# A change to a kernel

A Trainium2 kernel in raw Bass. Each change is traced through the code before it is run; then its result is given, and at the end why.

## The inputs

From the reference program:

~~~python
D_MODEL = 2048
BATCH = 1
SEQ = 256
DEPTH = 2
CHUNK = 64
Q_BLOCK = 128
N_MIXERS = 2
N_MLA_LAYERS = (DEPTH + 1) // 2
N_FOX_LAYERS = DEPTH // 2
MLA_HEADS = 16
MLA_Q_LORA = 512
MLA_KV_LORA = 512
MLA_NOPE_DIM = 128
MLA_ROPE_DIM = 64
MLA_V_DIM = 128
ROPE_THETA = 10000.0
FOX_HEADS = 16
FOX_HEAD_DIM = D_MODEL // FOX_HEADS
D_FF = -(-8 * D_MODEL // (3 * 256)) * 256
DEEPNORM_ALPHA = (2 * DEPTH) ** 0.25
DEEPNORM_BETA = (8 * DEPTH) ** -0.25
LN_EPS = 1e-5
RMS_EPS = 1e-6
kernel_name = "hybrid_mla_fox_deepnorm_adaln_trunk"
~~~

The reference program's inputs, by name, type and shape:

~~~text
x: float32 [1, 256, 2048]
c: float32 [1, 2048]
positions: int32 [1, 256]
ada_w: float32 [2, 2048, 12288]
ada_b: float32 [2, 12288]
ln1_g: float32 [2, 2048]
ln1_b: float32 [2, 2048]
ln2_g: float32 [2, 2048]
ln2_b: float32 [2, 2048]
ffn_w1: float32 [2, 2048, 5632]
ffn_w3: float32 [2, 2048, 5632]
ffn_w2: float32 [2, 5632, 2048]
mla_w_down: float32 [1, 2048, 1088]
mla_q_norm: float32 [1, 512]
mla_w_uq: float32 [1, 512, 3072]
mla_kv_norm: float32 [1, 512]
mla_w_uk: float32 [1, 512, 2048]
mla_w_uv: float32 [1, 512, 2048]
mla_w_o: float32 [1, 2048, 2048]
fox_w_in: float32 [1, 2048, 6160]
fox_b_f: float32 [1, 16]
fox_w_o: float32 [1, 2048, 2048]
~~~

## The kernel

This version passes the check below. Parts that the changes do not touch are left out, as marked.

~~~python
from contextlib import ExitStack
import numpy as np
import concourse.bass as bass
from concourse import mybir
F32 = mybir.dt.float32
F32R = mybir.dt.float32r
I32 = mybir.dt.int32
ALU = mybir.AluOpType
ACT = mybir.ActivationFunctionType
P = 128
D = 2048
S = 256
T = S // P
KC = D // P
LAYERS = 2
CHUNK = 64
H = 16
DH = 128
LORA = 512
LC = LORA // P
ROPE = 64
RH = ROPE // 2
QH = DH + ROPE
ROPE_THETA = 10000.0
D_FF = -(-8 * D // (3 * 256)) * 256
ALPHA = (2 * LAYERS) ** 0.25
LN_EPS = 1e-5
RMS_EPS = 1e-6
MLA_SCALE = QH ** -0.5
FOX_SCALE = DH ** -0.5
MASKED = -1e30
NB = 512
UC = 2
UNIT = UC * NB
RING = 4
MODS = 6
SH_A, SC_A, G_A, SH_F, SC_F, G_F = range(MODS)
FF_PASSES = [6, 5]
assert sum(FF_PASSES) * NB == D_FF
U_CHUNKS = max(FF_PASSES) * NB // P
GROUPS = 4
HG = H // GROUPS
QB = HG * QH // 2
DOWN = 2 * LORA + ROPE
DOWN_SLOTS = 3
MLA_GROUP = 2 * 2 + 2 + 2
FOX_GROUP = 3 * KC // UC
PROJ = (GROUPS * MLA_GROUP, GROUPS * FOX_GROUP)
GROUP_UNITS = (MLA_GROUP, FOX_GROUP)
TICKS = H + 3
PAIRS = KC // UC
FIRST_OUT = 2 * PAIRS - 2
SPLIT = 4
OUT_PIECES = 4
FOX_F = PAIRS + 1
FOX_CUM = 2 * PAIRS + 3
ADA_HEAD = 2 * KC
ADA_ORDER = ([(0, q, c) for c in range(KC) for q in (SC_A, SH_A)]
             + [(l, q, c) for l, q in ((0, G_A), (0, SC_F), (0, SH_F), (0, G_F), (1, SC_A), (1, SH_A),
                                       (1, G_A), (1, SC_F), (1, SH_F), (1, G_F)) for c in range(KC)])
ADA_WIDE_UNTIL = 54
ADA_GATE_UNTIL = 64
def ada_slots():
    slots = []
    for n in range(len(ADA_ORDER)):
        if n < ADA_HEAD:
            slots.append(n % 7)
        elif n < ADA_WIDE_UNTIL:
            slots.append((2, 0, 1, 7, 8)[(n - ADA_HEAD) % 5])
        elif n < ADA_GATE_UNTIL:
            slots.append((2, 0, 1)[(n - ADA_WIDE_UNTIL) % 3])
        else:
            slots.append(n % 2)
    return slots
ADA_SLOT = ada_slots()
def ada_loads(n):
    return sum(s == ADA_SLOT[n] for s in ADA_SLOT[:n + 1])
def ada_slot_free(n):
    return max((m + 1 for m in range(n) if ADA_SLOT[m] == ADA_SLOT[n]), default=0)
def ada_last(slot):
    return 1 + max(n for n, s in enumerate(ADA_SLOT) if s == slot)
def ada_end(layer, part):
    return 1 + max(n for n, (l, q, c) in enumerate(ADA_ORDER) if (l, q) == (layer, part))
class Place:
    def __init__(self):
        self.unit = self.pe = self.block = self.turn = self.turn_act = self.step = self.ada = 0
        self.gate = self.halves = self.norm = 0
def pair_uses(block, pair):
    return (block + 1 - pair) // 2
def tick_gaps(layer, i):
    if i < H - HG:
        return (1, 1, 0, 0) if layer == 0 else (2, 2, 2, 0)
    if i < TICKS - 1:
        return 1, 1, 0, 0
    return 1, 0, 0, 1
def gate_parts(i):
    return {TICKS - 3: ((0, 4),), TICKS - 2: ((1, 5),), TICKS - 1: ((2, 6), (3, 4))}.get(i, ())
def out_unit(m):
    j, b = divmod(m, 2)
    return b, j
def two_pi_parts():
    left, parts = 2 * np.pi, []
    for _ in range(4):
        e = int(np.floor(np.log2(left)))
        piece = np.floor(left / 2.0 ** (e - 7)) * 2.0 ** (e - 7)
        parts.append(float(piece))
        left -= piece
    return parts + [float(np.float32(left))]
def trunk(nc, A, out):
    x_d = A["x"][0].rearrange("(t p) d -> p t d", p=P)
    out_d = out[0].rearrange("(t p) d -> p t d", p=P)
    base = -(-nc.sbuf_base // 32) * 32
    at = [base]
    def place_at(name, shape, dt, offset):
        return nc.alloc_sbuf_tensor_at(name, shape, dt, offset=offset)
    def new(name, shape, dt=F32):
        here = at[0]
        at[0] += -(-int(np.prod(shape[1:])) * 4 // 32) * 32
        return place_at(name, shape, dt, here)
    KB = 1024
    a0 = at[0]
    hT_hi = new("hT_hi", [P, KC, S], F32R)
    hT_lo = new("hT_lo", [P, KC, S], F32R)
    h32 = place_at("h32", [P, KC, S], F32, a0)
    down_w = place_at("down_w", [P, DOWN_SLOTS, DOWN], F32, a0 + 16 * KB)
    ada_wide = place_at("ada_wide", [P, 2, 2 * D], F32, a0)[:, :, D:2 * D]
    b0 = at[0]
    at[0] += 48 * KB
    ada_head = place_at("ada_head", [P, 4, D], F32, b0)
    qlT_hi = place_at("qlT_hi", [P, LC, S], F32R, b0)
    qlT_lo = place_at("qlT_lo", [P, LC, S], F32R, b0 + 4 * KB)
    kvT_hi = place_at("kvT_hi", [P, LC, S], F32R, b0 + 8 * KB)
    kvT_lo = place_at("kvT_lo", [P, LC, S], F32R, b0 + 12 * KB)
    mla_q = place_at("mla_q", [P, 2, T, HG * QH], F32, b0 + 16 * KB)
    kpe = place_at("kpe", [P, T, 2, P], F32, b0 + 44 * KB)
    cos = place_at("cos", [P, T, 2, RH], F32, b0 + 46 * KB)
    sin = place_at("sin", [P, T, 2, RH], F32, b0 + 46 * KB + KB // 2)
    mla_k = place_at("mla_k", [P, 2, T, NB], F32, b0 + 28 * KB)
    mla_v = place_at("mla_v", [P, 2, T, NB], F32, b0 + 36 * KB)
    lat = place_at("lat", [P, 2, T, LORA], F32, b0 + 36 * KB)
    early_o_hi = place_at("early_o_hi", [P, H - HG, S], F32R, b0)
    early_o_lo = place_at("early_o_lo", [P, H - HG, S], F32R, b0 + 12 * KB)
    fox_q = place_at("fox_q", [P, 2, T, NB], F32, b0 + 24 * KB)
    fox_k = place_at("fox_k", [P, 2, T, NB], F32, b0 + 32 * KB)
    fox_v = place_at("fox_v", [P, 2, T, NB], F32, b0 + 40 * KB)
    uT_hi = place_at("uT_hi", [P, U_CHUNKS, S], F32R, b0)
    uT_lo = place_at("uT_lo", [P, U_CHUNKS, S], F32R, b0 + 24 * KB)
    sums = place_at("sums", [P, T, NB], F32, b0 + 44 * KB)
    assert 24 + 4 * FF_PASSES[-1] <= 44
    c0 = at[0]
    ln_bc = new("ln_bc", [P, 2, D])
    qkT = place_at("qkT", [P, 2, 2 * S], F32, c0)
    qpT = place_at("qpT", [P, 2, S], F32, c0 + 4 * KB)
    kpT = place_at("kpT", [P, 2, S], F32, c0 + 6 * KB)
    p_sb = place_at("p_sb", [P, 2, 3 * P], F32, c0 + 8 * KB)
    pT = place_at("pT", [P, 2, 3 * P], F32, c0 + 11 * KB)
    ang = place_at("ang", [P, 6, T, RH], F32, c0 + 14 * KB)
    squares = place_at("squares", [P, 4, LORA], F32, c0)
    silu = place_at("silu", [P, T, NB], F32, c0)
    u = place_at("u", [P, T, NB], F32, c0 + 4 * KB)
# ... lines 161 to 169 left out
    rope_t = place_at("rope_t", [P, 4, T * HG * RH], F32, d0)
    ident = new("ident", [P, P])
    tri = new("tri", [P, S])
    mla_mask = new("mla_mask", [P, 3 * P])
    fox_mask = new("fox_mask", [P, 3 * P])
# ... lines 175 to 205 left out
    def ada_buffer(n):
        if ADA_SLOT[n] < 2:
            return ada_w[:, ADA_SLOT[n], :]
        if ADA_SLOT[n] == 2:
            return gate[:, :]
        if ADA_SLOT[n] >= 7:
            return ada_wide[:, ADA_SLOT[n] - 7, :]
        return ada_head[:, ADA_SLOT[n] - 3, :]
    def o_chunk(layer, h):
        if layer == 0 or h >= H - HG:
            return hT_hi[:, h, :], hT_lo[:, h, :]
        return early_o_hi[:, h, :], early_o_lo[:, h, :]
    with ExitStack() as ctx:
        ps = ctx.enter_context(nc.psum_tensor("ps", [P, 8, NB], F32))
        def sem(name):
            return ctx.enter_context(nc.semaphore(name))
# ... lines 222 to 246 left out
        dve_step = sem("dve_step")
        angles = sem("angles")
        sincos = sem("sincos")
# ... lines 250 to 289 left out
        def flat(tile):
            return tile[:, :, :].rearrange("p c s -> p (c s)")
        def unit_width(layer, k):
            return QB if layer == 0 and k % MLA_GROUP < 4 else NB
# ... lines 294 to 307 left out
            def load(source):
                s = pl.unit % RING
                if pl.unit >= RING:
                    sp.wait_ge(lo_ready, pl.unit - RING + 1)
                sp.dma_start(raw[:, s, 0:source.shape[-1]], source).then_inc(raw_in[s], 16)
                pl.unit += 1
            def load_ln(k, names, layer, wait, value):
                sp.wait_ge(wait, value)
                for j, name in enumerate(names):
                    sp.dma_start(ln_bc[:, j, :], A[name][layer].partition_broadcast(P)
                                 ).then_inc(ln_in, 16)
            def load_out(layer, w):
                for m in range(2 * PAIRS):
                    b, j = out_unit(m)
                    load(w[b * PAIRS + j])
                for n in range(2 * PAIRS, 4 * PAIRS):
                    if n == 2 * PAIRS + RING:
                        load_ln(2 * layer, ("ln1_g", "ln1_b"), layer, o_lo, H * (layer + 1))
                    load(w[n])
# ... lines 327 to 365 left out
        def _(pool):
            def load_ada(n):
                l, q, c = ADA_ORDER[n]
                if ada_slot_free(n):
                    pool.wait_ge(ada_done, ada_slot_free(n))
                if ADA_SLOT[n] >= 7 and not ada_slot_free(n):
                    pool.wait_ge(down_used, KC)
                pool.dma_start(ada_buffer(n), A["ada_w"][l, q, c]).then_inc(ada_in[ADA_SLOT[n]], 16)
            for n in range(7):
                load_ada(n)
            nc.gpsimd.memset(ident[:, :], 0.0).then_inc(consts, 1)
            nc.gpsimd.memset(tri[:, :], 1.0).then_inc(consts, 1)
            nc.gpsimd.memset(mla_mask[:, :], 0.0).then_inc(consts, 1)
            nc.gpsimd.memset(fox_mask[:, :], 0.0).then_inc(consts, 1)
            nc.gpsimd.memset(kpe[:, :, :, :], 0.0).then_inc(consts, 1)
            pool.wait_ge(consts, 5)
            nc.gpsimd.affine_select(out=ident[:, :], in_=ident[:, :], compare_op=ALU.not_equal,
                                    fill=1.0, base=0, pattern=[[-1, P]],
                                    channel_multiplier=1).then_inc(consts, 1)
            nc.gpsimd.affine_select(out=tri[:, 0:P], in_=tri[:, 0:P], compare_op=ALU.is_ge,
                                    fill=0.0, base=0, pattern=[[1, P]],
                                    channel_multiplier=-1).then_inc(consts, 1)
            for o in (0, 2 * P):
                nc.gpsimd.memset(mla_mask[0:CHUNK, o + CHUNK:o + P], MASKED).then_inc(consts, 1)
                nc.gpsimd.affine_select(out=fox_mask[:, o:o + P], in_=fox_mask[:, o:o + P],
                                        compare_op=ALU.is_ge, fill=MASKED, base=0,
                                        pattern=[[-1, P]], channel_multiplier=1).then_inc(consts, 1)
            for n in range(7, len(ADA_ORDER)):
                load_ada(n)
        @block.scalar
        def _(act):
# ... lines 397 to 408 left out
            def split():
                s, n = pl.unit % RING, width[pl.unit]
                act.wait_ge(raw_in[s], 16 * (pl.unit // RING + 1))
                if pl.unit >= RING:
                    act.wait_ge(units_used, pl.unit - RING + 1)
                nc.scalar.activation(whi[:, s, 0:n], raw[:, s, 0:n], ACT.Copy).then_inc(hi_ready, 1)
                pl.unit += 1
            def ahead():
                while pl.unit < min(pl.pe + RING, len(width)):
                    split()
            def units(n):
                for _ in range(n):
                    pl.pe += 1
                    ahead()
            def free_pair(ins):
                ins.then_inc(pair_read[pl.block % 2], 1)
                pl.block += 1
            def evict(dst, scale=1.0):
                act.wait_ge(units_used, pl.pe)
                p = 2 * (pl.block % 2)
                for t in range(T):
                    ins = nc.scalar.activation(dst(t), ps[:, p + t, :][:, 0:dst(t).shape[-1]], ACT.Copy,
                                               scale=scale if isinstance(scale, float) else scale(t))
                free_pair(ins)
# ... lines 433 to 460 left out
            def turn_plain(dst, chunk):
                act.wait_ge(turned, pl.turn + 1)
                nc.scalar.activation(flat(dst)[:, chunk * S:(chunk + UC) * S], ps[:, 4 + pl.turn % 2, :],
                                     ACT.Copy).then_inc(turned_act, 1)
                pl.turn += 1
                pl.turn_act += 1
            def turn_gain(dst, b, gain):
                act.wait_ge(turned, pl.turn + 1)
                for c in range(UC):
                    n = UC * b + c
                    ins = nc.scalar.activation(dst[:, n, :], ps[:, 4 + pl.turn % 2, c * S:(c + 1) * S],
                                               ACT.Copy, scale=nrm_col[:, gain + n:gain + n + 1])
                ins.then_inc(turned_act, 1)
                pl.turn += 1
                pl.turn_act += 1
            def normalise(k, t, a, b):
                act.wait_ge(nmean_ready, T * k + t + 1)
                nc.scalar.activation(xa[:, t, a:b], xa[:, t, a:b], ACT.Identity, scale=rstd[:, t:t + 1],
                                     bias=nmean[:, t:t + 1]).then_inc(norm_act, 1)
            def deviation(k, t):
                act.wait_ge(var_ready, T * k + t + 1)
                nc.scalar.activation(root[:, t:t + 1], var[:, t:t + 1], ACT.Sqrt).then_inc(root_ready, 1)
# ... lines 483 to 505 left out
            def norm_out():
                for t in range(T):
                    deviation(3, t)
                    for n in range(OUT_PIECES):
                        normalise(3, t, n * NB, (n + 1) * NB)
                pl.pe += SPLIT
            def proj_done(layer, k):
# ... lines 513 to 525 left out
                if layer == 1 and r % PAIRS == PAIRS - 1:
# ... lines 527 to 530 left out
                    evict(lambda t: dst[:, g % 2, t, :])
            def gate_copy(part, bank):
                act.wait_ge(gate_turned, pl.gate + 1)
                nc.scalar.activation(gate[:, part * NB:(part + 1) * NB], ps[:, bank, :], ACT.Copy
                                     ).then_inc(gate_copied, 1)
                pl.gate += 1
            def attention(layer, scale):
                rotary = layer == 0
                done = [GROUP_UNITS[layer]]
                def gap(n):
                    for _ in range(n):
                        units(1)
                        if done[0] < PROJ[layer]:
                            proj_done(layer, done[0])
                        done[0] += 1
                def scale_p(g):
                    act.wait_ge(inv_ready, g + 1)
                    for t, a, b in ((0, 0, P), (1, P, 3 * P)):
                        ins = nc.scalar.activation(p_sb[:, g % 2, a:b], p_sb[:, g % 2, a:b], ACT.Copy,
                                                   scale=pinv[:, g % 2, t:t + 1])
                    ins.then_inc(p_scaled, 1)
                def o_high(i):
                    act.wait_ge(pv_done, H * layer + i + 1)
                    if layer == 0 and i == H // 2:
                        act.wait_ge(ada_done, ada_last(7))
                    nc.scalar.activation(o_chunk(layer, i)[0], ps[:, 7, 0:S], ACT.Copy
                                         ).then_inc(o_hi, 1)
                for i in range(TICKS):
# ... lines 559 to 592 left out
                    if 2 <= i <= H + 1:
# ... lines 594 to 597 left out
                        nc.scalar.activation(pT[:, m % 2, :], ps[:, 6, 0:3 * P], ACT.Copy
                                             ).then_inc(pT_copied, 1)
                    for part, bank in gate_parts(i):
                        if part == 0:
                            act.wait_ge(ada_done, ada_last(2))
                        gate_copy(part, bank)
                o_high(H - 1)
                gap(gaps[3])
            def w_o():
                units(2 + 2 * PAIRS - SPLIT)
                pl.block += 4
# ... lines 609 to 698 left out
        def _(dve):
# ... lines 700 to 702 left out
            def mark(ins):
                ins.then_inc(dve_step, 1)
                pl.step += 1
            def own():
                dve.wait_ge(dve_step, pl.step)
            def chain(ins):
                mark(ins)
                own()
            def split():
                s = pl.unit % RING
                n = KC * H if pl.unit == narrow else UNIT
                if pl.unit < PROJ[0]:
                    n = UC * unit_width(0, pl.unit)
                dve.wait_ge(hi_ready, pl.unit + 1)
                nc.vector.tensor_tensor(wlo[:, s, 0:n], raw[:, s, 0:n], whi[:, s, 0:n].bitcast(F32),
                                        ALU.subtract).then_inc(lo_ready, 1)
                pl.unit += 1
            def ahead():
                while pl.unit < min(pl.pe + RING, total):
                    split()
            def units(n):
                for _ in range(n):
                    pl.pe += 1
                    ahead()
# ... lines 727 to 738 left out
            def units_with_ada(n, spare=0):
                for k in range(n):
                    units(1)
                    if pl.pe % 3 == 0 and k < n - spare:
                        ada()
            def turn_affine(first):
                dve.wait_ge(turned_act, pl.turn_act + 1)
                o = slice(first * S, (first + UC) * S)
                src = tmp[:, pl.turn % 2, :]
                chain(nc.vector.tensor_copy(flat(hT_hi)[:, o], src))
                nc.vector.tensor_tensor(flat(hT_lo)[:, o], src, flat(hT_hi)[:, o].bitcast(F32),
                                        ALU.subtract).then_inc(turned_out, 1)
                pl.turn += 1
                pl.turn_act += 1
# ... lines 753 to 770 left out
            def turn_plain(hi, lo, chunk):
                dve.wait_ge(turned_act, pl.turn_act + 1)
                o = slice(chunk * S, (chunk + UC) * S)
                nc.vector.tensor_tensor(flat(lo)[:, o], ps[:, 4 + pl.turn % 2, :],
                                        flat(hi)[:, o].bitcast(F32), ALU.subtract
                                        ).then_inc(turned_out, 1)
                pl.turn += 1
                pl.turn_act += 1
# ... lines 779 to 789 left out
            def turns_written():
                dve.wait_ge(turned_out, pl.turn)
            def newton(rstd, root, var, nt):
                chain(nc.vector.reciprocal(rstd, root))
                chain(nc.vector.tensor_tensor(nt, rstd, rstd, ALU.mult))
                chain(nc.vector.tensor_tensor(nt, nt, var, ALU.mult))
                chain(nc.vector.tensor_scalar(nt, nt, -0.5, 1.5, ALU.mult, ALU.add))
                return nc.vector.tensor_tensor(rstd, rstd, nt, ALU.mult)
# ... lines 798 to 825 left out
            def weigh(t, col):
                pair = pl.block % 2
                return nc.vector.tensor_tensor(sums[:, t, :], ps[:, 2 * pair + t, :],
                                               gate[:, col * NB:(col + 1) * NB], ALU.mult)
            def add_up(t, col):
                x = xa[:, t, col * NB:(col + 1) * NB]
                mark(nc.vector.tensor_tensor(x, x, sums[:, t, :], ALU.add))
            def statistics(t, col):
                mark(nc.vector.bn_stats(stats[:, t, col * 6:(col + 1) * 6],
                                        xa[:, t, col * NB:(col + 1) * NB]))
# ... lines 836 to 848 left out
            def normalise(k, t):
                dve.wait_ge(nmean_ready, T * k + t + 1)
                x = xa[:, t, 0:NB]
                nc.vector.tensor_scalar(x, x, rstd[:, t:t + 1], nmean[:, t:t + 1], ALU.mult, ALU.add
                                        ).then_inc(norm_dve, 1)
# ... lines 854 to 862 left out
            def second_half():
                dve.wait_ge(units_used, pl.pe)
                weigh(1, 3).then_inc(pair_read[pl.block % 2], 1)
                pl.block += 1
                dve.wait_ge(pair_read[1 - pl.block % 2], pair_uses(pl.block, 1 - pl.block % 2))
# ... lines 868 to 899 left out
                def piece(t, n):
                    dve.wait_ge(norm_act, 4 * 3 + t * OUT_PIECES + n + 1)
                    x, g, b = (y[:, n * NB:(n + 1) * NB] for y in (xa[:, t, :], ln_bc[:, 0, :],
                                                                   ln_bc[:, 1, :]))
                    chain(nc.vector.tensor_tensor(x, x, g, ALU.mult))
                    nc.vector.tensor_tensor(x, x, b, ALU.add).then_inc(out_ready, 1)
# ... lines 906 to 931 left out
            def rope(x0, x1, cs, sn, t0, t1, t2, t3):
                mark(nc.vector.tensor_tensor(t0, x0, cs, ALU.mult))
                mark(nc.vector.tensor_tensor(t1, x1, sn, ALU.mult))
                mark(nc.vector.tensor_tensor(t2, x0, sn, ALU.mult))
                mark(nc.vector.tensor_tensor(t3, x1, cs, ALU.mult))
                own()
                return t0, t1, t2, t3
# ... lines 939 to 971 left out
                def gap(n):
                    for _ in range(n):
                        units(1)
                        if done[0] < PROJ[layer]:
                            proj_done(layer, done[0])
                        done[0] += 1
                def o_low(i):
                    dve.wait_ge(o_hi, H * layer + i + 1)
                    if layer == 0 and i == H // 2:
                        dve.wait_ge(ada_done, ada_last(8))
                    hi, lo = o_chunk(layer, i)
                    nc.vector.tensor_tensor(lo, ps[:, 7, 0:S], hi.bitcast(F32), ALU.subtract
                                            ).then_inc(o_lo, 1)
# ... lines 985 to 1013 left out
            def w_o(layer):
# ... lines 1015 to 1017 left out
                for b in range(2):
                    pl.pe += 1
                    residual(b, True)
                    ahead()
                for k in range(PAIRS):
                    units(1)
                    if layer == 0 and k % 2 == 1:
                        ada()
                residual(2, True)
                for k in range(PAIRS - SPLIT):
                    units(1)
# ... lines 1029 to 1064 left out
            dve.wait_ge(bias_ready, 1)
            ada(4)
            dve.wait_ge(small_in, 16 * n_small)
            chain(nc.vector.tensor_copy(pos_f[:, :], pos_i[:, :]))
            for t in range(T):
                mark(nc.vector.tensor_scalar(ang[:, 0, t, :], inv[:, :], pos_f[:, t:t + 1], None,
                                             ALU.mult))
            own()
            whole = 1.5 * 2.0 ** 23
            chain(nc.vector.tensor_scalar(ang[:, 1, :, :], ang[:, 0, :, :],
                                          float(1 / (2 * np.pi)), None, ALU.mult))
            chain(nc.vector.tensor_scalar(ang[:, 1, :, :], ang[:, 1, :, :], whole, None, ALU.add))
            chain(nc.vector.tensor_scalar(ang[:, 1, :, :], ang[:, 1, :, :], -whole, None, ALU.add))
            for piece in two_pi_parts():
                chain(nc.vector.scalar_tensor_tensor(out=ang[:, 0, :, :], in0=ang[:, 1, :, :],
                                                     scalar=-piece, in1=ang[:, 0, :, :],
                                                     op0=ALU.mult, op1=ALU.add))
            chain(nc.vector.tensor_scalar(ang[:, 4, :, :], ang[:, 0, :, :], 3.1415925, -3.1415925,
                                          ALU.min, ALU.max))
            chain(nc.vector.tensor_scalar(ang[:, 2, :, :], ang[:, 4, :, :], -1.0, None, ALU.mult))
            chain(nc.vector.tensor_tensor(ang[:, 3, :, :], ang[:, 4, :, :], ang[:, 2, :, :],
                                          ALU.max))
            nc.vector.tensor_scalar(ang[:, 5, :, :], ang[:, 3, :, :], -1.0, float(np.pi / 2),
                                    ALU.mult, ALU.add).then_inc(angles, 1)
            ada(ADA_HEAD - 4)
            ahead()
            dve.wait_ge(down_used, KC)
            nc.vector.tensor_copy(lat[:, 0, 1, :], ps[:, 1, :]).then_inc(lat_dve, 1)
            nc.vector.tensor_copy(lat[:, 1, 1, :], ps[:, 3, :]).then_inc(lat_dve, 1)
            for b in range(2):
                turn_gain(qlT_hi, qlT_lo, b, 0)
            for b in range(2):
                turn_gain(kvT_hi, kvT_lo, b, LC)
            dve.wait_ge(ssq_ready, 1)
            nc.vector.tensor_scalar(lat_var[:, :], ssq[:, :], 1.0 / LORA, RMS_EPS,
                                    ALU.mult, ALU.add).then_inc(lat_var_ready, 1)
            dve.wait_ge(lat_root_ready, 1)
            newton(lat_rstd[:, :], lat_root[:, :], lat_var[:, :], lat_nt[:, :]).then_inc(lat_rstd_ready, 1)
            dve.wait_ge(sincos, 1)
            rope_keys()
            for k in range(MLA_GROUP):
                if k % 2 == 1:
                    ada()
                units(1)
                proj_done(0, k)
            pl.turn += 1
            attention(0, MLA_SCALE, mla_mask)
            w_o(0)
            ada(max(0, ada_end(0, SH_F) - pl.ada))
            norm_turn(0, (0, 0, 0, SH_F, SC_F))
            ffn(0)
            ada(max(0, ada_end(1, SH_A) - pl.ada))
            norm_turn(1, (2, 0, 1, SH_A, SC_A))
            units(PAIRS - SPLIT - T)
            pl.block += 1
            units(1)
            f = [logf[:, n, :, :] for n in range(8)]
            dve.wait_ge(units_used, narrow + 1)
            nc.vector.tensor_copy(f_row[:, :], ps[0:H, 6, 0:S]).then_inc(f_done, 1)
            for k in range(PAIRS, FOX_F + 1):
                units(1)
                proj_done(1, k)
            dve.wait_ge(turned, pl.turn + 1)
            nc.vector.tensor_tensor(f[2], ps[:, 4 + pl.turn % 2, 0:T * H].rearrange(
                                        "p (t h) -> p t h", t=T),
                                    bf[:, :].unsqueeze(1).to_broadcast([P, T, H]), ALU.add
                                    ).then_inc(turned_out, 1)
            pl.turn += 1
            turns_written()
            chain(nc.vector.tensor_scalar(f[3], f[2], -1.0, None, ALU.mult))
            nc.vector.tensor_tensor(f[0], f[2], f[3], ALU.max).then_inc(logf_in, 1)
            mark(nc.vector.tensor_scalar(f[7], f[2], 0.0, None, ALU.min))
            dve.wait_ge(expf, 1)
            chain(nc.vector.tensor_scalar(f[3], f[1], 2.0, None, ALU.add))
            chain(nc.vector.reciprocal(f[5], f[3]))
            chain(nc.vector.tensor_tensor(f[4], f[1], f[5], ALU.mult))
            chain(nc.vector.tensor_tensor(f[5], f[4], f[4], ALU.mult))
            chain(nc.vector.tensor_scalar(f[6], f[5], 1.0 / 15, None, ALU.mult))
            for n in (13, 11, 9, 7, 5, 3):
                chain(nc.vector.scalar_tensor_tensor(out=f[6], in0=f[6], scalar=1.0 / n, in1=f[5],
                                                     op0=ALU.add, op1=ALU.mult))
            chain(nc.vector.scalar_tensor_tensor(out=f[6], in0=f[6], scalar=1.0, in1=f[4],
                                                 op0=ALU.add, op1=ALU.mult))
            nc.vector.scalar_tensor_tensor(out=f[7], in0=f[6], scalar=-2.0, in1=f[7],
                                           op0=ALU.mult, op1=ALU.add).then_inc(logf_ready, 1)
            for k in range(FOX_F + 1, FOX_GROUP):
                units(1)
                if k % 4 == 3 and pl.ada < ada_end(1, SH_F):
                    ada()
                proj_done(1, k)
                if k == FOX_CUM:
                    dve.wait_ge(turned, pl.turn + 1)
                    nc.vector.tensor_scalar(cumT[:, :], ps[0:H, 4 + pl.turn % 2, 0:S], -1 / FOX_SCALE,
                                            None, ALU.mult).then_inc(turned_out, 1)
                    pl.turn += 1
            attention(1, FOX_SCALE, fox_mask)
            w_o(1)
            ada(max(0, ada_end(1, SH_F) - pl.ada))
            norm_turn(2, (0, 1, 1, SH_F, SC_F))
            ffn(1)
            norm_out()
            assert pl.unit == total and pl.ada == len(ADA_ORDER)
        @block.tensor
        def _(pe):
            pl = Place()
            def bank_free():
                if pl.turn >= 2:
                    pe.wait_ge(turned_out, pl.turn - 1)
            def turn(tile, c0=0):
                bank_free()
                for c in range(UC):
                    for t in range(T):
                        o = c * S + t * P
                        ins = nc.tensor.transpose(ps[:, 4 + pl.turn % 2, o:o + P],
                                                  tile(t, c0 + c), ident[:, :])
                ins.then_inc(turned, 1)
                pl.turn += 1
            def gate_turn(layer, q, part, bank):
                pe.wait_ge(ada_done, ada_end(layer, q))
                for c in range(4):
                    n = 4 * part + c
                    column = mod[:, layer * MODS + q, n:n + 1]
                    ins = nc.tensor.matmul(ps[:, bank, c * P:(c + 1) * P],
                                           column.to_broadcast([P, P]), ident[:, :],
                                           start=True, stop=True)
                ins.then_inc(gate_turned, 1)
                pl.gate += 1
            def unit(pair, width, parts, first, end):
                s = pl.unit % RING
                pe.wait_ge(hi_ready, pl.unit + 1)
                for c, (hi, lo) in enumerate(parts):
                    w_hi = whi[:, s, c * width:(c + 1) * width]
                    for a in (hi, lo):
                        for t in range(T):
                            nc.tensor.matmul(ps[:, 2 * pair + t, 0:width], a[:, t * P:(t + 1) * P],
                                             w_hi, start=(first and c == 0 and a is hi), stop=False)
                pe.wait_ge(lo_ready, pl.unit + 1)
                for c, (hi, lo) in enumerate(parts):
                    w_lo = wlo[:, s, c * width:(c + 1) * width]
                    for t in range(T):
                        ins = nc.tensor.matmul(ps[:, 2 * pair + t, 0:width], hi[:, t * P:(t + 1) * P],
                                               w_lo, start=False, stop=(end and c == UC - 1))
                ins.then_inc(units_used, 1)
                pl.unit += 1
            def part(slot, pair, t, parts, low, first, end):
                for c, (hi, lo) in enumerate(parts):
                    w = (wlo if low else whi)[:, slot, c * NB:(c + 1) * NB]
                    for a in ((hi,) if low else (hi, lo)):
                        ins = nc.tensor.matmul(ps[:, 2 * pair + t, :], a[:, t * P:(t + 1) * P], w,
                                               start=(first and c == 0 and a is hi),
                                               stop=(end and c == UC - 1))
                return ins
            def split_end(units):
                pair = pl.block % 2
                for t in range(T):
                    for k, parts in enumerate(units):
                        n = pl.unit + k
                        pe.wait_ge(hi_ready, n + 1)
                        part(n % RING, pair, t, parts, False, False, False)
                        pe.wait_ge(lo_ready, n + 1)
                        ins = part(n % RING, pair, t, parts, True, False, k == SPLIT - 1)
                        if t == T - 1:
                            ins.then_inc(units_used, 1)
                    if t == 0:
                        ins.then_inc(half_done, 1)
                pl.unit += SPLIT
                pl.block += 1
            def pair_free(block):
                if block >= 2:
                    pe.wait_ge(pair_read[block % 2], pair_uses(block, block % 2))
            def product(j, chunks, hi, lo, width=NB):
                if j == 0:
                    pair_free(pl.block)
                unit(pl.block % 2, width,
                     [(hi[:, UC * j + c, :], lo[:, UC * j + c, :]) for c in range(UC)],
                     j == 0, UC * (j + 1) == chunks)
                if UC * (j + 1) == chunks:
                    pl.block += 1
            def norm_turn(k):
                def half_turn(t, first):
                    bank_free()
                    for c in range(4):
                        ins = nc.tensor.transpose(ps[:, 4 + pl.turn % 2, c * P:(c + 1) * P],
                                                  xa[:, t, (first + c) * P:(first + c + 1) * P], ident[:, :])
                    ins.then_inc(turned, 1)
                    pl.turn += 1
                def ready(t, m):
                    if m % 2 == 0:
                        pe.wait_ge(h_split, 4 * k + 2 * t + m // 2 + 1)
                    else:
                        pe.wait_ge(turned_out, first + 2 * t + m // 2 + 1)
                pe.wait_ge(gate_copied, pl.gate)
                first = pl.turn
                pair = pl.block % 2
                chunks = [[(hT_hi[:, UC * m + c, :], hT_lo[:, UC * m + c, :]) for c in range(UC)]
                          for m in range(SPLIT)]
                pe.wait_ge(norm_dve, T * k + 1)
                half_turn(0, 0)
                pe.wait_ge(norm_act, 4 * k + 1)
                half_turn(0, 4)
                pair_free(pl.block)
                for m in range(SPLIT):
                    ready(0, m)
                    pe.wait_ge(hi_ready, pl.unit + m + 1)
                    part((pl.unit + m) % RING, pair, 0, chunks[m], False, m == 0, False)
                pe.wait_ge(norm_dve, T * k + 2)
                half_turn(1, 0)
                for m in range(SPLIT):
                    pe.wait_ge(lo_ready, pl.unit + m + 1)
                    part((pl.unit + m) % RING, pair, 0, chunks[m], True, False, False)
                pe.wait_ge(norm_act, 4 * k + 3)
                half_turn(1, 4)
                for m in range(SPLIT):
                    ready(1, m)
                    slot = (pl.unit + m) % RING
                    part(slot, pair, 1, chunks[m], False, m == 0, False)
                    part(slot, pair, 1, chunks[m], True, False, False).then_inc(units_used, 1)
                    if m == 0:
                        pe.wait_ge(norm_act, 4 * k + 4)
                    turn(lambda t, c: xa[:, t, c * P:(c + 1) * P], 8 + UC * m)
                pl.unit += SPLIT
                for m in range(SPLIT, PAIRS):
                    pe.wait_ge(turned_out, first + m + 1)
                    product(m, KC, hT_hi, hT_lo)
            def projection(layer, k):
                g, r = divmod(k, GROUP_UNITS[layer])
                if layer == 1:
                    product(r % PAIRS, KC, hT_hi, hT_lo)
                elif r < 4:
                    product(r % 2, LC, qlT_hi, qlT_lo, QB)
                else:
                    product(r % 2, LC, kvT_hi, kvT_lo)
            def out_product(layer, m):
                b, j = out_unit(m)
                if j == 0:
                    pair_free(pl.block + b)
                pe.wait_ge(o_lo, H * layer + UC * (j + 1))
                unit((pl.block + b) % 2, NB, [o_chunk(layer, UC * j + c) for c in range(UC)],
                     j == 0, j == PAIRS - 1)
            def attention(layer, q_tile, qpe_tile, k_tile, v_tile):
                rotary = qpe_tile is not None
                done = [GROUP_UNITS[layer]]
                def gap(n):
                    for _ in range(n):
                        if done[0] < PROJ[layer]:
                            projection(layer, done[0])
                        else:
                            out_product(layer, done[0] - PROJ[layer])
                        done[0] += 1
                def evicted(h, n):
                    for pair in range(2):
                        pe.wait_ge(pair_read[pair], pair_uses(first_block + h // HG * blocks + n, pair))
                blocks = 4 if rotary else 3
                first_block = pl.block - blocks
                for i in range(TICKS):
                    gaps = tick_gaps(layer, i)
                    g = H * layer + i
                    if i < H:
                        evicted(i, blocks - 1)
                        if i >= 1:
                            pe.wait_ge(qk_copied, g)
                        else:
                            pe.wait_ge(turned_out, pl.turn)
                        for n, tile in enumerate((q_tile, k_tile)):
                            for t in range(T):
                                o = n * S + t * P
                                ins = nc.tensor.transpose(ps[:, 4, o:o + P], tile(t, i), ident[:, :])
                        ins.then_inc(qk_turned, 1)
                    gap(gaps[0])
                    if rotary and i < H and i % 2 == 0:
                        pe.wait_ge(q_roped, 2 + i // HG)
                        if i >= 4:
                            pe.wait_ge(o_lo, i - 3)
                        for t in range(T):
                            ins = nc.tensor.transpose(ps[:, 7, S + t * P:S + (t + 1) * P],
                                                      qpe_tile(t, i), ident[:, :])
                        ins.then_inc(qp_turned, 1)
                    if 1 <= i <= H:
                        m = g - 1
                        pe.wait_ge(qk_copied, m + 1)
                        if rotary:
                            pe.wait_ge(qp_copied, m // 2 + 1)
                        if i >= 2:
                            pe.wait_ge(masked, m)
                        for t, a, n in ((0, 0, P), (1, P, S)):
                            o = ps[:, 5, a:a + n]
                            q = slice(t * P, (t + 1) * P)
                            nc.tensor.matmul(o, qkT[:, m % 2, q], qkT[:, m % 2, S:S + n],
                                             start=True, stop=False)
                            if rotary:
                                ins = nc.tensor.matmul(o, qpT[:, m // 2 % 2, q], kpT[:, m % 2, 0:n],
                                                       start=False, stop=True)
                            else:
                                head = ident[0:H, i - 1:i]
                                ins = nc.tensor.matmul(o, head.to_broadcast([H, P]), cumT[:, 0:n],
                                                       start=False, stop=True)
                        ins.then_inc(scored, 1)
                    gap(gaps[1])
                    if 2 <= i <= H + 1:
                        m = g - 2
                        pe.wait_ge(p_scaled, m + 1)
                        if i >= 3:
                            pe.wait_ge(pT_copied, m)
                        for n in range(3):
                            ins = nc.tensor.transpose(ps[:, 6, n * P:(n + 1) * P],
                                                      p_sb[:, m % 2, n * P:(n + 1) * P], ident[:, :])
                        ins.then_inc(p_turned, 1)
                    gap(gaps[2])
                    if i >= 3:
                        m = g - 3
                        evicted(i - 3, blocks)
                        pe.wait_ge(pT_copied, m + 1)
                        if i >= 4:
                            pe.wait_ge(o_lo, m)
                        if rotary and i < H:
                            pe.wait_ge(qp_copied, i // 2 + 1)
                        nc.tensor.matmul(ps[:, 7, 0:S], v_tile(0, i - 3), pT[:, m % 2, 0:S],
                                         start=True, stop=False)
                        nc.tensor.matmul(ps[:, 7, P:S], v_tile(1, i - 3), pT[:, m % 2, S:3 * P],
                                         start=False, stop=True).then_inc(pv_done, 1)
                    for part, bank in gate_parts(i):
                        if part == 0:
                            pe.wait_ge(qk_copied, H * (layer + 1))
                        elif part == 1:
                            pe.wait_ge(masked, H * (layer + 1))
                        elif part == 2:
                            pe.wait_ge(pT_copied, H * (layer + 1))
                        else:
                            pe.wait_ge(gate_copied, pl.gate - 2)
                        gate_turn(layer, G_A, part, bank)
                    gap(gaps[3])
            def w_o(layer):
                out_product(layer, FIRST_OUT)
                out_product(layer, FIRST_OUT + 1)
                pl.block += 2
                parts = [[o_chunk(layer, UC * j + c) for c in range(UC)] for j in range(PAIRS)]
                for b in range(2):
                    pair_free(pl.block)
                    for j in range(PAIRS - SPLIT * b):
                        unit(pl.block % 2, NB, parts[j], j == 0, j == PAIRS - 1)
                    if b == 0:
                        pl.block += 1
                split_end(parts[PAIRS - SPLIT:])
            def ffn(l):
                def turn_u():
                    pair = 1 - pl.block % 2
                    pe.wait_ge(pair_read[pair], pair_uses(pl.block, pair))
                    for b in range(2):
                        turn(lambda t, c: u[:, t, c * P:(c + 1) * P], UC * b)
                for n, nb in enumerate(FF_PASSES):
                    for i in range(nb):
                        if (n, i) == (0, 0):
                            norm_turn(2 * l)
                        else:
                            for j in range(PAIRS):
                                product(j, KC, hT_hi, hT_lo)
                        if i > 0:
                            pair = pl.block % 2
                            pe.wait_ge(pair_read[pair], pair_uses(pl.block, pair))
                            for b in range(2):
                                turn(lambda t, c: u[:, t, c * P:(c + 1) * P], UC * b)
                        for j in range(PAIRS):
                            product(j, KC, hT_hi, hT_lo)
                    for b in range(4):
                        count = 4 * nb // UC
                        end = SPLIT if n == len(FF_PASSES) - 1 and b == 3 else 0
                        for j in range(count - end):
                            if b == 0 and j == 0:
                                pe.wait_ge(turned_out, pl.turn)
                            if b == 0 and j == 2:
                                turn_u()
                                u_turned = pl.turn
                            if n == 0 and b == 0 and 3 <= j < 7:
                                if j >= 5:
                                    pe.wait_ge(gate_copied, pl.gate - 1)
                                gate_turn(l, G_F, j - 3, 6 + (j - 3) % 2)
                            if b == 0 and j == (4 * nb - 4) // UC:
                                pe.wait_ge(turned_out, u_turned)
                            product(j, 4 * nb, uT_hi, uT_lo)
                        if end:
                            split_end([[(uT_hi[:, UC * j + c, :], uT_lo[:, UC * j + c, :])
                                        for c in range(UC)] for j in range(count - end, count)])
            pe.wait_ge(consts, n_consts)
            pe.wait_ge(x_in, 16)
            def turn_x(c):
                if c >= 2:
                    pe.wait_ge(h_ready, c - 1)
                for t in range(T):
                    ins = nc.tensor.transpose(ps[:, 4 + c % 2, t * P:(t + 1) * P],
                                              xa[:, t, c * P:(c + 1) * P], ident[:, :])
                ins.then_inc(x_turned, 1)
            turn_x(0)
            turn_x(1)
            for c in range(KC):
                pe.wait_ge(h_ready, c + 1)
                pe.wait_ge(down_in[c % DOWN_SLOTS], 16 * (c // DOWN_SLOTS + 1))
                w = down_w[:, c % DOWN_SLOTS, :]
                for t in range(T):
                    a = h32[:, c, t * P:(t + 1) * P]
                    for which in range(2):
                        nc.tensor.matmul(ps[:, 2 * which + t, :], a,
                                         w[:, which * LORA:(which + 1) * LORA],
                                         start=(c == 0), stop=(c == KC - 1))
                    ins = nc.tensor.matmul(ps[:, 6 + t, 0:ROPE], a, w[:, 2 * LORA:DOWN],
                                           start=(c == 0), stop=(c == KC - 1))
                ins.then_inc(down_used, 1)
                if c + 2 < KC:
                    turn_x(c + 2)
            pe.wait_ge(lat_act, 1)
            for which in range(2):
                pe.wait_ge(lat_dve, which + 1)
                for b in range(2):
                    turn(lambda t, c: lat[:, which, t, c * P:(c + 1) * P], UC * b)
                if which == 0:
                    pe.wait_ge(turned_out, 2)
            for k in range(MLA_GROUP):
                if k == 4:
                    pe.wait_ge(turned_out, 4)
                projection(0, k)
                if k == 4:
                    pe.wait_ge(q_roped, 1)
                    for twin in range(2):
                        for t in range(T):
                            o = twin * S + t * P
                            ins = nc.tensor.transpose(ps[:, 4 + pl.turn % 2, o:o + P],
                                                      kpe[:, t, twin, :], ident[:, :])
                    ins.then_inc(turned, 1)
                    pl.turn += 1
            def local(tile):
                return lambda t, h: tile[:, (h // HG) % 2, t, (h % HG) * DH:(h % HG + 1) * DH]
            def mla_part(h, t, o):
                o += (h % HG) // 2 * QB
                return mla_q[:, (h // HG) % 2, t, o:o + DH]
            attention(0, lambda t, h: mla_part(h, t, h % 2 * DH), lambda t, h: mla_part(h, t, 2 * DH),
                      local(mla_k), local(mla_v))
            w_o(0)
            ffn(0)
            norm_turn(1)
            s = pl.unit % RING
            pe.wait_ge(lo_ready, pl.unit + 1)
            o = ps[0:H, 6, 0:S]
            for c in range(KC):
                w_hi, w_lo = (x[:, s, c * H:(c + 1) * H] for x in (whi, wlo))
                nc.tensor.matmul(o, w_hi, hT_hi[:, c, :], start=(c == 0), stop=False)
                nc.tensor.matmul(o, w_lo, hT_hi[:, c, :], start=False, stop=False)
                ins = nc.tensor.matmul(o, w_hi, hT_lo[:, c, :], start=False, stop=(c == KC - 1))
            ins.then_inc(units_used, 1)
            pl.unit += 1
            for k in range(PAIRS, FOX_GROUP):
                projection(1, k)
                if k == FOX_F:
                    pe.wait_ge(f_done, 1)
                    bank_free()
                    for t in range(T):
                        ins = nc.tensor.transpose(ps[:, 4 + pl.turn % 2, t * H:(t + 1) * H],
                                                  f_row[:, t * P:(t + 1) * P], ident[0:H, 0:H])
                    ins.then_inc(turned, 1)
                    pl.turn += 1
                if k == FOX_CUM:
                    pe.wait_ge(logf_ready, 1)
                    bank_free()
                    nc.tensor.matmul(ps[0:H, 4 + pl.turn % 2, 0:S], logf[:, 7, 0, :], tri[:, :],
                                     start=True, stop=False)
                    nc.tensor.matmul(ps[0:H, 4 + pl.turn % 2, P:S], logf[:, 7, 1, :], tri[:, 0:P],
                                     start=False, stop=True).then_inc(turned, 1)
                    pl.turn += 1
            attention(1, local(fox_q), None, local(fox_k), local(fox_v))
            w_o(1)
            ffn(1)
_INS = ["x", "c", "positions", "ada_w", "ada_b", "ln1_g", "ln1_b", "ln2_g", "ln2_b",
        "ffn_w1", "ffn_w3", "ffn_w2", "mla_w_down", "mla_q_norm", "mla_w_uq", "mla_kv_norm",
        "mla_w_uk", "mla_w_uv", "mla_w_o", "fox_w_in", "fox_b_f", "fox_w_o"]
def pack(w, width=NB):
    l, k, n = w.shape
    units = w.reshape(l, k // (UC * P), UC, P, n // width, width).transpose(0, 4, 1, 3, 2, 5)
    return np.ascontiguousarray(units).reshape(l, -1, P, UC * width)
def columns(v):
    return v.reshape(-1, P).T
def kernel(**inputs):
    from concourse.bacc import Bacc
    from concourse.bass_utils import run_bass_kernel_spmd
    nc = Bacc("TRN2", target_bir_lowering=False, num_devices=1)
    given = {name: np.ascontiguousarray(inputs[name]) for name in _INS}
    arrays = {name: given[name] for name in ("x", "c", "ln1_g", "ln1_b", "ln2_g", "ln2_b",
                                             "fox_b_f")}
    for name in ("ffn_w1", "ffn_w3", "ffn_w2", "mla_w_uk", "mla_w_uv", "mla_w_o", "fox_w_o"):
        arrays[name] = pack(given[name])
    heads = given["mla_w_uq"].reshape(1, LORA, H // 2, 2, QH)
    rotary = heads[..., DH:].reshape(1, LORA, H // 2, 2, RH, 2).transpose(0, 1, 2, 5, 3, 4)
    arrays["mla_w_uq"] = pack(np.concatenate(
        [heads[..., :DH].reshape(1, LORA, H // 2, 2 * DH), rotary.reshape(1, LORA, H // 2, 2 * ROPE)],
        axis=3).reshape(1, LORA, H * QH), QB)
    key = given["mla_w_down"][:, :, 2 * LORA:].reshape(1, D, RH, 2).transpose(0, 1, 3, 2)
    arrays["mla_w_down"] = np.ascontiguousarray(np.concatenate(
        [given["mla_w_down"][:, :, :2 * LORA], key.reshape(1, D, ROPE)], axis=2))
    arrays["fox_w_in"] = pack(given["fox_w_in"][:, :, :3 * D])
    arrays["fox_w_f"] = np.ascontiguousarray(
        given["fox_w_in"][0, :, 3 * D:].reshape(KC, P, H).transpose(1, 0, 2)).reshape(P, KC * H)
    arrays["ada_w"] = np.ascontiguousarray(given["ada_w"].transpose(0, 2, 1)).reshape(
        LAYERS, MODS, KC, P, D)
    arrays["cols"] = np.ascontiguousarray(np.concatenate(
        [columns(given[name]) for name in ("ln1_g", "ln1_b", "ln2_g", "ln2_b", "mla_q_norm", "mla_kv_norm",
                                           "ada_b")], axis=1))
    arrays["pos"] = np.ascontiguousarray(given["positions"][0].reshape(T, P).T)
    arrays["inv_freq"] = (np.float32(ROPE_THETA) ** (-np.arange(0, ROPE, 2, dtype=np.float32)
                                                     / np.float32(ROPE))).astype(np.float32)
    A = {name: nc.dram_tensor(f"in_{name}", a.shape, mybir.dt.from_np(a.dtype),
                              kind="ExternalInput").ap() for name, a in arrays.items()}
    out = nc.dram_tensor("out", (1, S, D), F32, kind="ExternalOutput").ap()
    trunk(nc, A, out)
    r = run_bass_kernel_spmd(nc, [{f"in_{n}": a for n, a in arrays.items()}], core_ids=[0])
    return r.results[0]["out"]
~~~

## The check

Each version is built for the chip and then run in the instruction-level simulator with its race detector on. The run must end, and the outputs must be finite and agree with the reference within bounds. A version can fail by a data race, a semaphore race, a deadlock, NaN or inf, wrong values, a read of memory that it has not written, or a refusal by the build. The simulator fills memory that was never written with NaN and refuses most reads of bytes that still belong to an earlier tile. The race detector takes semaphore waits and drains, with what follows from them, as order. Queue order serves between TensorE's matmuls and transposes, except in the row-tile case below; on another engine it does not order a compute instruction's write after an earlier compute instruction's read, whatever the distance. It also counts as data races, when nothing orders them, two engines on one PSUM bank and 32-partition quadrant, reads included; two matmuls from different row tiles of one tiling mode into one bank and quadrant; and two Pool instructions in which different Q7 cores both read or both write the same 16 partitions, the cores being counted from each operand's start partition. A wait on an engine's compute instruction covers its earlier compute instructions. Most reads of SBUF or PSUM bytes last written under another tensor's name are refused, padding included.

## Change 1, to the kernel above

~~~diff
--- before.py
+++ after.py
@@ -52,6 +52,7 @@
 FIRST_OUT = 2 * PAIRS - 2
 SPLIT = 4
 OUT_PIECES = 4
+STIR = 16
 FOX_F = PAIRS + 1
 FOX_CUM = 2 * PAIRS + 3
 ADA_HEAD = 2 * KC
@@ -1167,6 +1168,9 @@
         @block.tensor
         def _(pe):
             pl = Place()
+            def stir(n, bank):
+                for _ in range(n):
+                    nc.tensor.matmul(ps[:, bank, S:2 * S], ident[:, :], tri[:, :], start=True, stop=True)
             def bank_free():
                 if pl.turn >= 2:
                     pe.wait_ge(turned_out, pl.turn - 1)
@@ -1255,6 +1259,8 @@
                         pe.wait_ge(turned_out, first + 2 * t + m // 2 + 1)
                 pe.wait_ge(gate_copied, pl.gate)
                 first = pl.turn
+                if k == 0:
+                    stir(STIR, 6)
                 pair = pl.block % 2
                 chunks = [[(hT_hi[:, UC * m + c, :], hT_lo[:, UC * m + c, :]) for c in range(UC)]
                           for m in range(SPLIT)]
@@ -1262,6 +1268,7 @@
                 half_turn(0, 0)
                 pe.wait_ge(norm_act, 4 * k + 1)
                 half_turn(0, 4)
+                stir(3, 6)
                 pair_free(pl.block)
                 for m in range(SPLIT):
                     ready(0, m)
@@ -1470,6 +1477,9 @@
                 ins.then_inc(down_used, 1)
                 if c + 2 < KC:
                     turn_x(c + 2)
+                if c == KC - 2:
+                    stir(5, 4)
+            stir(2, 4)
             pe.wait_ge(lat_act, 1)
             for which in range(2):
                 pe.wait_ge(lat_dve, which + 1)
@@ -1477,6 +1487,7 @@
                     turn(lambda t, c: lat[:, which, t, c * P:(c + 1) * P], UC * b)
                 if which == 0:
                     pe.wait_ge(turned_out, 2)
+            stir(4, 3)
             for k in range(MLA_GROUP):
                 if k == 4:
                     pe.wait_ge(turned_out, 4)
~~~

### Trace

1. The hunks in order:
 - `STIR = 16` is a constant.
 - `stir(n, bank)` issues n matmuls into `ps[:, bank, 256:512]`, reading `ident` and `tri`, with no semaphore.
 - `norm_turn` with k == 0 adds 16 of them into bank 6, after the `gate_copied` wait.
 - `norm_turn` for every k adds 3 into bank 6, after `half_turn(0, 4)`.
 - The down-projection loop adds 5 into bank 4 at c == 14, and 2 into bank 4 after the loop.
 - After the latent turns there are 4 into bank 3.

2. Operands. `ident` is [128,128] F32, `tri` is [128,256] F32, and the output is [128,256] fp32, 1 KiB inside one 2 KiB bank. The passing code already multiplies with `tri[:, :]` and `ident[:, :]` as F32. The pool memsets all of `tri` to 1.0 before `affine_select` rewrites columns 0:128, so both halves are written. PE has `pe.wait_ge(consts, n_consts)` ahead of every stir. The value of `n_consts` is unseen, but `turn_x(0)` needs `ident` behind the same wait. The shapes and memories are legal.

3. Bank 4 at c = 14. Could the reader of `turn_x(14)`, which lands in bank 4 + 14 % 2 = 4, still be busy? This iteration began with `pe.wait_ge(h_ready, 15)`, and chunk 14 is the fifteenth. The same count frees a bank in `turn_x`: chunk c waits h_ready c-1, the count for chunk c-2. So the bank 4 read is over. `c + 2 < KC` is 16 < 16, so no turn follows; `turn_x(15)` went to bank 5 at c = 13. At c = 15 the bank is untouched, and `stir(2, 4)` repeats the write on PE itself. The affine code is partly left out; the printed handshake decides.

4. After those stirs, the first `turn` has pl.turn = 0 and writes bank 4 on the same queue. The Trainium skill states that MATMULs start and complete in program order, so the turn's data land last. Consumers wait `turned`, whose increment covers the earlier stirs.

5. Does `start=True` disturb an open sum? The PSUM page says it clears bits over one bank and the written quadrants. At c = 14 the open sums lie in banks 0 to 3, 6 and 7; bank 4 holds none.

6. Bank 3. It held the kv latent, t = 1 (2 * 1 + 1). DVE reads it in `nc.vector.tensor_copy(lat[:, 1, 1, :], ps[:, 3, :]).then_inc(lat_dve, 1)`; PE passes `pe.wait_ge(lat_dve, 2)` before the second pair of turns, hence before the stir.

7. Could ScalarE, whose latent squares are unseen, read bank 3 later? Projection units 2 and 3 are block 1, banks 2 and 3, and `pair_free(1)` does not wait. Their waits are hi_ready and lo_ready of units 0 to 3. DVE's `ahead()` finishes those four splits before `down_used`, so they all precede the `lat_dve` increments. The `turned_out` 4 wait comes only at k == 4. Block 1 therefore gains no order over the stir, and any such late read would already race with block 1 itself.

8. What remains in bank 3: unit 2 starts with start=True at width 384, clears the bits and overwrites 0:384. The eviction reads only the destination width. Leftover columns 384:512 are overwritten by later 512-wide groups that also start.

9. Bank 6 with k = 0. The attention gate parts are (0,4), (1,5), (2,6), (3,4), so pl.gate = 4. `pe.wait_ge(gate_copied, pl.gate)` stands above the stir, so the ScalarE copy of bank 6 is done. Part 2 was itself written after `pT_copied` 16, so the pT reads are over. W_o uses pairs 0 and 1 only.

10. With k = 1, ffn(0) put gate parts into banks 6, 7, 6, 7; pl.gate = 8 and all are waited for. The narrow product then writes `ps[0:H, 6, 0:S]` afterwards with its own start, and DVE reads it after `units_used` of a later PE instruction. With k = 2, pl.gate = 12 covers both the fox gate and, by order, the f read (`f_done`).

11. Inside `norm_turn`, the three stirs sit between the turns and `part` into pair banks; no group is open in bank 6. Later gate turns in `ffn` come after on PE and signal `gate_turned`. All stirs use the full 128 rows, so no second row tile appears.

12. Semaphores: no count changes and no new wait, so no deadlock arises. No consumer uses stir output before an overwriting turn or group. The riskiest access is `stir(4, 3)`, closed by the `lat_dve` 2 wait together with block 1's equal exposure. The forecast is that the version passes.

Verdict before the run: it passes the check (chance of passing: 94 in 100).

### Result

The version passed the check. It also gave the right result on a Trainium2 chip.

## Why change 1 passed

A near version failed with a data race:

~~~text
PsumBankConflict: PSUM bank conflict (core 0): DVE READ(ps) and the earlier PE WRITE(ps) both use PSUM bank 6, partitions 0-31, and nothing orders them: the earlier instruction is PE instruction #155 and engine DVE is only synchronized with PE instructions through #151.
Prior Instruction I-8491 :  PE Matmult out=[dt.float32@ps_set+3328:[[4096, 128], [1, 256]]] in=[dt.float32@tri_94_set:[[256, 128], [1, 256]], dt.float32@ident_93_set:[[128, 128], [1, 128]]] start_tensor_calc=True stop_tensor_calc=True tile_size=(128, 128) tile_position=(0, 0) 
[cut]
~~~

From that version to this one:

~~~diff
--- before.py
+++ after.py
@@ -1488,5 +1488,5 @@
                 if which == 0:
                     pe.wait_ge(turned_out, 2)
-            stir(4, 6)
+            stir(4, 3)
             for k in range(MLA_GROUP):
                 if k == 4:
~~~

The easiest place to break was the four matmuls placed just before the `MLA_GROUP` loop. The rope-key part of the down projection is accumulated in `ps[:, 6 + t, 0:ROPE]`, so bank 6 holds data that DVE takes out later, probably in `rope_keys()`, whose body is not printed. DVE calls it after `dve.wait_ge(sincos, 1)`, and a PE wait that is likely to cover it, `pe.wait_ge(q_roped, 1)`, comes inside the loop at k == 4.

The near version had `stir(4, 6)` there. Its message names a PE write of 256 columns at `ps_set+3328`, which is 6 * 512 + 256, so bank 6, with `tri` and `ident` as operands, against a DVE read of bank 6. The columns differ, but the rule stated by the message and the PSUM page goes by bank and 32-partition quadrant.

With `stir(4, 3)` the target is bank 3. DVE's printed read of it, `nc.vector.tensor_copy(lat[:, 1, 1, :], ps[:, 3, :]).then_inc(lat_dve, 1)`, is the second `lat_dve` increment, and PE passes `pe.wait_ge(lat_dve, which + 1)` with which = 1 before the stir. Any unseen ScalarE read of bank 3 is not shown; the clean run covers it.

The trace in hindsight. The forecast was right. Step 6 decided it, with the `lat_dve` 2 wait. Step 5 lists banks 0 to 3, 6 and 7 alike as open sums; what makes bank 6 wrong at this spot is that DVE has still to read it, while its read of bank 3 is already covered, and the trace did not draw that contrast.

The count in step 10 holds: layer 0 attention gives 4, ffn(0) 4 and layer 1 attention 4, so `pl.gate` is 12 at k = 2. 

Step 3 rested on the code that reads the turned chunks and raises `h_ready`, which is not printed, and step 7 on unseen ScalarE squares; the run settles both doubts for the checker.

To carry over. When filler matmuls are added into a PSUM bank, list every engine that still has to read that whole bank, whatever columns it uses, and find the wait on the tensor queue that covers each read before the filler.
